# A change to a kernel

A Trainium2 kernel in Tile for eight cores. Each change is traced through the code before it is run; then its result is given, and at the end why.

## The inputs

From the reference program:

~~~python
D_MODEL = 1024
BATCH = 1
SEQ = 256
DEPTH = 2
D_SSD = D_MODEL
SSD_HEADDIM = 64
SSD_HEADS = D_SSD // SSD_HEADDIM
SSD_GROUPS = 4
HEADS_PER_GROUP = SSD_HEADS // SSD_GROUPS
SSD_STATE = 128
CHUNK = 128
CONV_WIDTH = 3
CONV_XBC = D_SSD + 2 * SSD_GROUPS * SSD_STATE
D_SC = D_MODEL
SC_GROUPS = 16
D_MIX = D_SSD + D_SC
D_FF = ((8 * D_MODEL // 3 + 255) // 256) * 256
RMS_EPS = 1e-5
DT_MIN = 1e-3
DT_MAX = 1e-1
IN_COLS = D_SSD + CONV_XBC + 2 * SSD_HEADS + 3 * D_SC
SPLIT_POINTS = (D_SSD,
                D_SSD + CONV_XBC,
                D_SSD + CONV_XBC + SSD_HEADS,
                D_SSD + CONV_XBC + 2 * SSD_HEADS,
                D_SSD + CONV_XBC + 2 * SSD_HEADS + D_SC,
                D_SSD + CONV_XBC + 2 * SSD_HEADS + 2 * D_SC)
kernel_name = 'bidir_hybrid_ssd_shortconv_convffn'
_first_inputs = setup_float32
_narrow_inputs = setup_float32
~~~

The reference program's inputs, by name, type and shape, before any split over the cores:

~~~text
x: bfloat16 [1, 256, 1024]
w_in: bfloat16 [2, 1024, 6176]
conv_xbc_w: bfloat16 [2, 3, 2048]
conv_xbc_b: bfloat16 [2, 2048]
dt_bias_f: bfloat16 [2, 16]
dt_bias_b: bfloat16 [2, 16]
a_log_f: bfloat16 [2, 16]
a_log_b: bfloat16 [2, 16]
d_skip: bfloat16 [2, 16]
ssd_norm_w: bfloat16 [2, 1024]
sc_conv_w: bfloat16 [2, 3, 1024]
w_out: bfloat16 [2, 2048, 1024]
norm1_w: bfloat16 [2, 1024]
norm2_w: bfloat16 [2, 1024]
w_ffn_up: bfloat16 [2, 1024, 5632]
ffn_conv_w: bfloat16 [2, 3, 5632]
ffn_conv_b: bfloat16 [2, 5632]
w_ffn_down: bfloat16 [2, 2816, 1024]
final_norm_w: bfloat16 [1024]
~~~

## The kernel

This version passes the check below. Parts that the changes do not touch are left out, as marked.

~~~python
import numpy as np
import ml_dtypes
import concourse.bass as bass
import concourse.tile as tile
from concourse import mybir
F32 = mybir.dt.float32
BF = mybir.dt.bfloat16
ACT = mybir.ActivationFunctionType
OP = mybir.AluOpType
ALL8 = ("core_a", "core_b", "hbm")
L = 256
EPS = 1e-5
DFF = 2816
FC = 352
TW = (128, 128, 96)
LNEXP = "natural_log_exp_and_others"
EXPTANH = "exp_and_others"
SILU = "silu_and_others"
def input_shard_spec():
    return {
        "w_out": (None, None, ALL8),
        "w_ffn_down": (None, None, ALL8),
# ... lines 23 to 32 left out
def kernel(tc: tile.TileContext, ins: dict, outs: list) -> None:
# ... lines 34 to 45 left out
    ):
        def bank(name, dt=F32, w=512):
            return ps.tile([128, w], dt, name=name, tag="bank")
        xt = sb.tile([128, 2, 1024], BF, name="xt")
        eye = sb.tile([128, 128], BF, name="eye")
        nc.scalar.dma_start(out=eye[:], in_=eye_d[:])
        n1r = sb.tile([8, 128], BF, name="n1r")
# ... lines 53 to 57 left out
        cst = sb.tile([128, 512], BF, name="cst")
        ident = eye[:]
        upm, lom, aft, bef = [cst[:, 128 * i : 128 * i + 128] for i in range(4)]
        vr = sb.tile([8, 128], BF, name="vr")
        hr = sb.tile([2, 10], BF, name="hr")
        selt = sb.tile([128, 2, 256], BF, name="selt")
        def load_heads(eng, js):
            names = ("dt_bias_f", "dt_bias_b", "a_log_f", "a_log_b", "d_skip")
            for j in js:
                eng.dma_start(out=hr[:, 2 * j : 2 * j + 2], in_=ins[names[j]][:, :])
        load_heads(nc.gpsimd, (0, 1))
        R8 = sb.tile([8, 1216], BF, name="R8")
        nc.vector.memset(R8[:, 384:512], 0.0)
        Rb = sb.tile([128, 384], BF, name="Rb")
# ... lines 72 to 74 left out
        def bc_view(a):
            return a[:, 1024:2048].rearrange("r (j c) -> r j c", j=2)[:, :, bass.ds(bco, 128)]
        ones_b = sb.tile([128, 256], BF, name="ones_b")
        nc.vector.memset(ones_b[:], 1.0)
        eps = sb.tile([128, 1], F32, name="eps")
        nc.vector.memset(eps[:], EPS)
        nc.vector.memset(Rb[:], 0.0)
        rawBC = sb.tile([128, 2, 258], BF, name="rawBC")
        xraw = sb.tile([128, 258], BF, name="xraw")
        ucv = sb.tile([128, 258], BF, name="ucv")
        rawF = [sb.tile([128, 2, 258], BF, name=f"rawF{t}") for t in range(3)]
# ... lines 86 to 106 left out
        W = [{}, {}]
        def load(l, names, after=None):
            d = W[l]
            wi = w_in[l].rearrange("(k p) c -> p k c", p=128)
            offs = {
                "B": (sp // 2) * 128 + 2048,
                "C": (sp // 2) * 128 + 2560,
                "xs": sp * 128 + 1024,
                "z": sp * 128,
                "c": sp * 128 + 4128,
                "v": sp * 128 + 5152,
                "b": sp * 128 + 3104,
            }
            todo = []
            for name in names:
                name, _, part = name.partition(".")
                k0, k1 = map(int, part.split("-")) if part else (0, 8)
                ks = slice(k0, k1)
                if name == "dt":
                    t = sb.tile([128, 8, 32], BF, name=f"w_dt{l}")
                    todo.append((t[:], wi[:, :, 3072:3104]))
                elif name in offs:
                    t = d[name] if k0 else sb.tile([128, 8, 128], BF, name=f"w_{name}{l}")
                    todo.append((t[:, ks], wi[:, ks, bass.ds(offs[name], 128)]))
                elif name == "out":
                    t = sb.tile([128, 16, 128], BF, name=f"w_out{l}")
                    wo = ins["w_out"][l].rearrange("(k p) c -> p k c", p=128)
                    todo += [(t[:, 0:8], wo[:, 0:8]), (t[:, 8:16], wo[:, 8:16])]
                elif name in ("upg", "upu"):
                    g = int(name == "upu")
                    if "up" not in d:
                        d["up"] = sb.tile([128, 2, 8, FC], BF, name=f"w_up{l}")
                    t = d["up"]
                    wu = ins["w_ffn_up"][l].rearrange("(k p) c -> p k c", p=128)
                    todo.append((t[:, g, ks], wu[:, ks, bass.ds(sp * FC + g * DFF, FC)]))
                elif name == "dn":
                    t = sb.tile([128, 8, 3, 128], BF, name=f"w_dn{l}")
                    wd = ins["w_ffn_down"][l]
                    todo.append(
                        (
                            t[:, :, 0:2, :].rearrange("p r t c -> p r (t c)"),
                            wd.rearrange("(r f) c -> r (f c)", r=8)[:, 0 : 256 * 128].rearrange(
                                "r (p q) -> p r q", p=128
                            ),
                        )
                    )
                    todo.append((t[0:96, :, 2], wd.rearrange("(r f) c -> f r c", r=8)[256:352]))
                d[name] = t
            for dst, src in todo:
                i = nc.sync.dma_start(out=dst, in_=src)
                if after is not None:
                    tc.add_manual_dep(
                        i.ins,
                        after.ins.name,
                        mybir.DependencyInfo(mybir.DependencyClass.Sync, mybir.DependencyReason.DATA),
                        reason="weight load paced behind the exchanges",
                    )
                    after = None
        load(0, ("B",))
        load(0, ("dt",))
        load_heads(nc.sync, (2, 3, 4))
        load(0, ("C",))
        nc.sync.dma_start(out=R8[0:6, 128:384].rearrange("r (j c) -> r j c", j=2), in_=bc_view(cw))
        nc.sync.dma_start(out=Rb[0:2, 128:384].rearrange("r (j c) -> r j c", j=2), in_=bc_view(cb))
        load(0, ("xs",))
        nc.sync.dma_start(out=R8[0:6, 0:128], in_=cw[:, bass.ds(sp * 128, 128)])
        nc.sync.dma_start(out=Rb[0:2, 0:128], in_=cb[:, bass.ds(sp * 128, 128)])
        load(0, ("z",))
        nc.sync.dma_start(out=vr[0:2, :], in_=ins["ssd_norm_w"][:, :])
        nc.sync.dma_start(out=R8[0:6, 384:512], in_=ins["sc_conv_w"].rearrange("l t c -> (l t) c"))
        load(0, ("c",))
        nc.sync.dma_start(out=vr[2:4, :], in_=ins["norm2_w"][:, :])
        def ffn_taps(r0, src):
            n = src.shape[0]
            nc.sync.dma_start(
                out=R8[r0 : r0 + n, 512:1216].rearrange("r (g c) -> r g c", g=2),
                in_=src.rearrange("r (g c) -> r g c", g=2)[:, :, bass.ds(sp * FC, FC)],
            )
        ffn_taps(0, ins["ffn_conv_w"].rearrange("l t c -> (l t) c"))
        load(0, ("v",))
        ffn_taps(6, ins["ffn_conv_b"])
        load(0, ("b", "out", "upg.0-4"))
        gp = nc.gpsimd.partition_id()
        fwb = sb.tile([128, 128], BF, name="fwb")
        nc.gpsimd.dma_start(out=fwb[:], in_=ins["final_norm_w"][:].unsqueeze(0).broadcast_to([128, 128]))
        nc.gpsimd.dma_start(out=vr[4:6, :], in_=ins["norm1_w"][:, bass.ds(gp * 128, 128)])
        gpar = [sb.tile([128, 8, 2], F32, name=f"gpar{l}") for l in range(2)]
        ysc_g = [sb.tile([128, 2, 8, 128], BF, name="yscg")] * 2
        yss_g = [sb.tile([128, 8, L], BF, name="yssg")] * 2
        h_g = [sb.tile([128, 2, 8, 128], BF, name=f"hg{l}") for l in range(3)]
        hpar = [sb.tile([8, L], BF, name=f"hpar{l}") for l in range(3)]
        act_g = [
            [sb.tile([TW[t], 8, L] if t < 2 else [TW[t], 2, 8, 128], BF, name=f"actg{t}") for t in range(3)]
        ] * 2
        fin_g = [sb.tile([128, 8, 128], BF, name=f"fin_g{c}") for c in range(2)]
        fin_s = [sb.tile([128, 8, 1], F32, name=f"fin_s{c}") for c in range(2)]
        shared = [*gpar, ysc_g[0], yss_g[0], *h_g, *hpar, *act_g[0], *fin_g, *fin_s]
        with tc.collective(replica_groups=groups, shared_outs=[t[:] for t in shared], sems=40) as cc:
            semi = iter(cc.sems)
            order = tc.manual_schedule()
            order.__enter__()
            dmy = pe.tile([128, 512], F32, name="dmy")
            def warm(n):
                for _ in range(n):
                    nc.tensor.matmul(dmy[:, 0:L], ones_b[:, 0:128], ones_b[:], start=True, stop=True)
            def gather(dst, src, pat="R p f -> S p R f"):
                s = next(semi)
                n = cc.remote_dma_broadcast_einops(dst, src, remote_sem=s, repeat=pat)
                cc.wait_inc(s, n, acquire=[dst])
            mk = sb.tile([1, 16], F32, name="mk")
            mki = iter(range(16))
            def mark():
                i = next(mki)
                return nc.gpsimd.memset(mk[:, i : i + 1], 0.0)
            def gather_row(dst, src):
                gather(dst, src, "R p f -> S (R p) f")
            def sumsq(name, src, dst_par):
                sq = w2.tile([128, L], BF, name=name + "_sq", tag="sq")
                for c in range(2):
                    hs = slice(128 * c, 128 * c + 128)
                    nc.scalar.activation(sq[:, hs], src[:, hs], ACT.Square)
                p = bank(name + "_sp")
                nc.tensor.matmul(p[:, 0:L], ones_b[:, 0:128], sq[:], start=True, stop=True)
                row = w2.tile([1, L], BF, name=name + "_row", tag="row")
                i = nc.vector.tensor_copy(row[:], p[0:1, 0:L])
                gather_row(dst_par[:], row[:])
                return i
            def rstd_mm(name, par, lhs, cols=False):
                p = bank(name + "_p")
                nc.tensor.matmul(p[:, 0:L], lhs, par[:], start=True, stop=True)
                if cols:
                    for c in range(2):
                        nc.tensor.matmul(
                            p[:, L + c : L + c + 1],
                            par[:, 128 * c : 128 * c + 128],
                            ones_b[0:8, 0:1],
                            start=True,
                            stop=True,
                        )
                return p
            def rstd_act(name, p, width, n=L):
                ln = w2.tile([128, 258], F32, name=name + "_ln", tag="rln")
                nc.scalar.activation(ln[:, 0:n], p[:, 0:n], ACT.Ln, scale=1.0 / width, bias=eps[:])
                r = w2.tile([128, 258], F32, name=name + "_r", tag="rr")
                nc.scalar.activation(r[:, 0:n], ln[:, 0:n], ACT.Exp, scale=-0.5)
                return r, ln
            vp = nc.vector.partition_id()
            warm(11)
            ss = sb.tile([128, 2], F32, name="ss")
            sqx = wk.tile([128, 1024], BF, name="sqx")
            nT = sb.tile([128, 8, L], BF, name="nT")
            pts = []
            for i in range(4):
# ... lines 260 to 269 left out
                if i == 0:
                    n1p = bank("n1p", BF, 128)
                    nc.tensor.transpose(n1p[:, 0:8], n1r[:], ident[0:8, 0:8])
                    n1w = sb.tile([128, 8], F32, name="n1w")
                    nc.vector.tensor_copy(n1w[:], n1p[:, 0:8])
                    for k in range(4):
                        nc.scalar.activation(
                            nT[:, k, 0:128], pt[:, 128 * k : 128 * k + 128], ACT.Copy, scale=n1w[:, k : k + 1]
                        )
                    nc.scalar.activation(sqx[:], xt[:, 1], ACT.Square, accum_out=ss[:, 1:2])
# ... lines 280 to 287 left out
            lss = sb.tile([128, 2], F32, name="lss")
            nc.scalar.activation(lss[:], ss[:], ACT.Ln, scale=1.0 / 1024, bias=eps[:])
            rs0 = sb.tile([128, 2], F32, name="rs0")
            nc.scalar.activation(rs0[:], lss[:], ACT.Exp, scale=-0.5)
            rsh = sb.tile([128, 2, 2], BF, name="rsh")
            nc.vector.tensor_copy(rsh[:, 0], rs0[:])
            nc.vector.tensor_tensor(rsh[:, 1], rs0[:], rsh[:, 0], OP.subtract)
            cvT = sb.tile([128, 4, 6], F32, name="cvT")
            fT = sb.tile([128, 2, 3, 8], F32, name="fT")
            dg = sb.tile([128, 2, 4, 3, 128], BF, name="dg")
            dI = sb.tile([128, 2, 2, 128], BF, name="dI")
            fdg = sb.tile([128, 2, 3, 3, 128], BF, name="fdg")
            def taps(dst, specs):
                p = bank("tp", BF, 64)
                for i, s in enumerate(specs):
                    n = s.shape[1]
                    nc.tensor.transpose(p[0:n, 8 * i : 8 * i + 6], s, ident[0:6, 0:6])
                nc.vector.tensor_copy(dst, p[:, 0 : 8 * len(specs)].rearrange("p (n f) -> p n f", f=8)[:, :, 0:6])
# ... lines 306 to 320 left out
            def make_dg(l, js, eng):
                for j in js:
                    diag(eng, dg[:, l, j], cvT[:, j, 3 * l : 3 * l + 3])
            def make_dI(l, eng):
                diag(eng, dI[:, l], dsk[:, l])
            def make_fdg(l, eng, gt):
                for g, t in gt:
                    n = TW[t]
                    diag(eng, fdg[0:n, g, t, :, 0:n], fT[0:n, g, t, 3 * l : 3 * l + 3])
            FG = [(0, 0), (0, 1), (1, 0), (0, 2), (1, 1), (1, 2)]
            pf = sb.tile([128, 6], F32, name="pf")
            h = sb.tile([128, L], F32, name="h0")
            def vec_params():
                p = bank("vp", BF, 16)
                nc.tensor.transpose(p[:, 0:6], vr[0:6], ident[0:6, 0:6])
                nc.vector.tensor_copy(pf[:], p[:, 0:6])
                nc.vector.tensor_scalar(pf[:, 0:2], pf[:, 0:2], 0.5, None, OP.mult)
                taps(cvT[:, 3:4], [R8[0:6, 384:512]])
                make_dg(0, (3,), nc.gpsimd)
            def ffn_params():
                p = bank("tpf", BF, 64)
                for g in range(2):
                    for t in range(3):
                        o = 512 + FC * g
                        s = R8[:, o + t : o + 256 : 2] if t < 2 else R8[:, o + 256 : o + 352]
                        nc.tensor.transpose(p[0 : TW[t], 24 * g + 8 * t : 24 * g + 8 * t + 8], s, ident[0:8, 0:8])
                pv = p[:, 0:48].rearrange("p (g t f) -> p g t f", g=2, t=3)
                nc.vector.tensor_copy(fT[:, :, 0:2], pv[:, :, 0:2])
                nc.vector.tensor_copy(fT[0:96, :, 2], pv[0:96, :, 2])
            def residual_input():
                p = bank("xsT", BF, 256)
                for c in range(2):
                    nc.tensor.transpose(p[:, 128 * c : 128 * c + 128], xs_sl[:, c], ident)
                return p
            for l in range(2):
                w = W[l]
                def nk(k, c=None, nT=nT, l=l):
                    if l == 0:
                        return nT[:, k] if c is None else nT[:, k, 128 * c : 128 * c + 128]
                    return nT[:, :, k] if c is None else nT[:, c, k]
                def proj(p, name, w=w, c=None):
                    for k in range(8):
                        nc.tensor.matmul(p, w[name][:, k], nk(k, c), start=k == 0, stop=k == 7)
                def two(t):
                    return t[:].rearrange("p (n f) -> p n f", n=2)
# ... lines 366 to 370 left out
                def my_dt(c, pdt=pdt):
                    v = pdt[:, 32 * c : 32 * c + 32].rearrange("p (j h) -> p j h", j=2)
                    return v[:, :, bass.ds(vp * 2, 2)]
                def proj_dt(c, w=w):
                    for k in range(8):
                        nc.tensor.matmul(
                            pdt[:, 32 * c : 32 * c + 32], nk(k, c), w["dt"][:, k], start=k == 0, stop=k == 7
                        )
                if l == 0:
# ... lines 380 to 382 left out
                    for ll in range(2):
                        nc.tensor.matmul(hp[:, 10 * ll : 10 * ll + 10], selt[0:2, ll, 0:128], hr[:], start=True, stop=True)
                    pr = bank("r0p")
                    for c in range(2):
                        for i in range(2):
                            nc.tensor.matmul(
                                pr[:, 128 * c : 128 * c + 128],
                                rsh[:, i, c : c + 1].broadcast_to([128, 128]),
                                ident,
                                start=i == 0,
                                stop=i == 1,
                            )
                    rstd = w2.tile([128, 258], F32, name="rstd0", tag="rr")
                    rcol = rs0
                    rsq = w2.tile([128, L], F32, name="rsq0", tag="rsq")
                    hb = sb.tile([128, 2, 10], F32, name="hb")
                    nc.vector.tensor_copy(hb[:], hp[:, 0:20].rearrange("p (l c) -> p l c", l=2))
                    xb = wk.tile([128, 2, 4], F32, name="xb")
# ... lines 401 to 411 left out
                    nx = wk.tile([128, 2, 4], F32, name="nx")
                    nc.vector.scalar_tensor_tensor(nx[:], xb[:], -1.0, xb[:], OP.mult, OP.min)
                    nA = sb.tile([128, 2, 4], F32, name="nA")
                    nc.scalar.copy(rstd[:, 0:L], pr[:, 0:L])
                    warm(2)
                    nc.vector.tensor_tensor(rawBC[:, 0, 1:257], pB[:, 0:L], rstd[:, 0:L], OP.mult)
                    proj(pC[:, 0:L], "C")
                else:
                    proj_dt(0)
                    proj(pB[:, 0:128], "B", c=0)
                    proj_dt(1)
                    proj(pB[:, 128:L], "B", c=1)
                    pr = rstd_mm("r1", hpar[1], ones_b[0:8, 0:128], cols=True)
                    rstd, ln1 = rstd_act("r1", pr, 1024, 258)
                    rcol = rstd[:, L:258]
                    rsq = w2.tile([128, L], F32, name="rsq1", tag="rsq")
                    for c in range(2):
                        proj(pC[:, 128 * c : 128 * c + 128], "C", c=c)
                if l == 1:
                    xb = wk.tile([128, 2, 4], F32, name="xb")
# ... lines 432 to 440 left out
                    nx = wk.tile([128, 2, 4], F32, name="nx")
                    nc.vector.scalar_tensor_tensor(nx[:], xb[:], -1.0, xb[:], OP.mult, OP.min)
                ex = wk.tile([128, 2, 4], F32, name="ex")
                nc.scalar.activation(ex[:], nx[:], ACT.Exp)
                lg = wk.tile([128, 2, 4], F32, name="lg")
# ... lines 446 to 451 left out
                dt = wk.tile([128, 2, 4], F32, name="dt")
                nc.vector.scalar_tensor_tensor(dt[:], xb[:], 0.0, lg[:], OP.max, OP.add)
                av = wk.tile([128, 2, 4], BF, name="av")
                nc.vector.scalar_tensor_tensor(
                    av[:], dt[:], -1.0, nA[:, l].unsqueeze(1).broadcast_to([128, 2, 4]), OP.mult, OP.mult
                )
                aup = wk.tile([128, 2, 2, 2, 128], BF, name="aup")
                def mk_aup(g):
                    (nc.vector if g == 0 else nc.gpsimd).tensor_tensor(
                        aup[:, g],
                        (upm if g == 0 else lom).unsqueeze(1).unsqueeze(1).broadcast_to([128, 2, 2, 128]),
                        av[:, :, 2 * g : 2 * g + 2].rearrange("p c h -> p h c").unsqueeze(3).broadcast_to([128, 2, 2, 128]),
                        OP.mult,
                    )
                mk_aup(1)
                dt8 = wk.tile([128, 2, 4], F32, name="dt8")
                nc.gpsimd.tensor_scalar(dt8[:], dt[:], 0.125, None, OP.mult)
                nc.vector.tensor_tensor(rawBC[:, 1, 1:257], pC[:, 0:L], rstd[:, 0:L], OP.mult)
                if l == 0:
                    dsk = sb.tile([128, 2, 2], F32, name="dsk")
                    nc.gpsimd.tensor_scalar(dsk[:], hb[:, :, 8:10], 0.5, None, OP.mult)
                    make_dI(0, nc.gpsimd)
                tBC = wk.tile([128, 2, L], F32, name="tBC")
                BC = wk.tile([128, 2, L], BF, name="BC")
# ... lines 476 to 509 left out
                ea = wk.tile([128, 4], F32, name="ea")
                nc.scalar.activation(ea[:], pcv[1][:, L : L + 4], ACT.Exp)
                wo = wk.tile([128, 2, 2], F32, name="wo")
# ... lines 513 to 516 left out
                E = wk.tile([128, 3, 2, 2, 128], BF, name="E")
                def diag_decay(g):
                    v = bank("vd")
                    nc.tensor.matmul(v[:], aft if g == 0 else bef, aup[:, g], start=True, stop=True)
                    nc.scalar.activation(
                        E[:, g], v[:].rearrange("p (h c f) -> p h c f", h=2, c=2), ACT.Exp
                    )
                def off_decay():
                    v = bank("voff")
                    for g in range(2):
                        nc.tensor.matmul(
                            v[:, 256 * g : 256 * g + 256], ones_b[:, 0:128], aup[:, g, :, 1 - g], start=True, stop=True
                        )
                    return v
                def off_exp(v):
                    nc.scalar.activation(
                        E[:, 2].rearrange("p h c f -> p c h f"),
                        v[:].rearrange("p (c h f) -> p c h f", c=2, h=2),
                        ACT.Exp,
                    )
# ... lines 537 to 544 left out
                tx = wk.tile([128, 256], F32, name="tx")
                nc.scalar.activation(tx[:], pcx[:, 0:L], ACT.Tanh, scale=0.5)
                xk = wk.tile([128, 2, 128], BF, name="xk")
# ... lines 548 to 550 left out
                xd = wk.tile([128, 2, 2, 2, 64], BF, name="xd")
# ... lines 552 to 558 left out
                xo = wk.tile([128, 2, 2, 64], BF, name="xo")
# ... lines 560 to 574 left out
                scs = wk.tile([128, 3, 2, 128], BF, name="scs")
# ... lines 576 to 591 left out
                M = wk.tile([128, 3, 2, 2, 128], BF, name="M")
# ... lines 593 to 599 left out
                zr = wk.tile([128, L], F32, name="zr")
                nc.vector.tensor_tensor(zr[:], pz[:, 0:L], rstd[:, 0:L], OP.mult)
                tz = wk.tile([128, L], F32, name="tz")
                nc.scalar.activation(tz[:], zr[:], ACT.Tanh, scale=0.5)
                nc.vector.tensor_tensor(
                    M[:, 2], E[:, 2], scs[:, 2].unsqueeze(1).broadcast_to([128, 2, 2, 128]), OP.mult
                )
                if l == 0:
                    xs_sl = wk.tile([128, 2, 128], BF, name="xs_sl")
                    nc.gpsimd.tensor_copy(xs_sl[:], xt[:, :, bass.ds(gp * 128, 128)])
                    ffn_params()
                    make_fdg(0, nc.gpsimd, FG[1:3])
                else:
                    make_fdg(1, nc.gpsimd, FG[3:])
                sz = wk.tile([128, L], F32, name="sz")
                nc.vector.scalar_tensor_tensor(sz[:], tz[:], 1.0, zr[:], OP.add, OP.mult)
                pc = bank("pc")
                def proj_c(ks, w=w):
                    for k in ks:
                        nc.tensor.matmul(pc[:, 0:L], w["c"][:, k], nk(k), start=k == 0, stop=k == 7)
                proj_c(range(5))
                y = bank("y")
                for hh in range(2):
                    for c in range(2):
                        o = y[64 * hh : 64 * hh + 64, 128 * c : 128 * c + 128]
                        q = 1 - c
                        nc.tensor.matmul(o, xk[:, c, 64 * hh : 64 * hh + 64], dI[:, l, hh], start=True, stop=False)
                        nc.tensor.matmul(o, xd[:, 0, c, hh], M[:, 0, hh, c], start=False, stop=False)
                        nc.tensor.matmul(o, xd[:, 1, c, hh], M[:, 1, hh, c], start=False, stop=False)
                        nc.tensor.matmul(o, xo[:, q, hh], M[:, 2, hh, q], start=False, stop=True)
                y2 = wk.tile([128, L], F32, name="y2")
                nc.vector.tensor_tensor(y2[:], y[:, 0:L], sz[:], OP.mult)
                yw = wk.tile([128, L], BF, name="yw")
                nc.vector.tensor_scalar(yw[:], y2[:], pf[:, l : l + 1], None, OP.mult)
                sq = w2.tile([128, L], BF, name="gsq", tag="sq")
                nc.scalar.activation(sq[:], y2[:], ACT.Square)
                nc.scalar.preload_act_table_set(LNEXP)
                proj_c(range(5, 8))
                pv = bank("pv")
                for k in range(8):
                    if k == 5:
                        pg = bank("pg")
                        for c in range(2):
                            nc.tensor.matmul(
                                pg[:, c : c + 1], sq[:, 128 * c : 128 * c + 128], ones_b[:, 0:1], start=True, stop=True
                            )
                        gcol = w2.tile([128, 2], F32, name="gcol", tag="gcol")
                        igc = nc.vector.tensor_copy(gcol[:], pg[:, 0:2])
                        gather(gpar[l][:], gcol[:])
                        gather(yss_g[l][:], yw[:])
                        load(l, ("upg.4-6",) if l == 0 else ("upg.0-2",), igc)
                    nc.tensor.matmul(pv[:, 0:L], w["v"][:, k], nk(k), start=k == 0, stop=k == 7)
                csb = wk.tile([128, L], BF, name="csb")
                nc.vector.tensor_tensor(csb[:], pc[:, 0:L], rsq[:], OP.mult)
                nc.vector.tensor_tensor(ucv[:, 1:257], pv[:, 0:L], csb[:], OP.mult)
                pb = bank("pb")
                proj(pb[:, 0:L], "b")
                def group_rms(l=l):
                    gs = wk.tile([128, 2, 4], F32, name="gs")
                    nc.vector.tensor_reduce(
                        gs[:],
                        gpar[l][:].rearrange("p (g r) c -> p c g r", r=2),
                        axis=mybir.AxisListType.X,
                        op=OP.add,
                    )
                    gl = wk.tile([128, 8], F32, name="gl")
                    nc.scalar.activation(
                        gl[:], gs[:].rearrange("p c g -> p (c g)"), ACT.Ln, scale=1.0 / 1024, bias=eps[:]
                    )
                    gr = wk.tile([128, 8], BF, name="gr")
                    nc.scalar.activation(gr[:], gl[:], ACT.Exp, scale=-0.5)
                    return gr
                if l == 1:
                    gr = group_rms()
                pcs = bank("csc")
                for t in range(3):
                    nc.tensor.matmul(pcs[:, 0:L], dg[:, l, 3, t], ucv[:, t : t + L], start=t == 0, stop=t == 2)
                if l == 0:
                    gr = group_rms()
                    make_fdg(0, nc.scalar, FG[:1])
                bsb = wk.tile([128, L], F32, name="bsb")
                nc.vector.tensor_tensor(bsb[:], pb[:, 0:L], rstd[:, 0:L], OP.mult)
                for c in range(2):
                    ys = w2.tile([128, 128], BF, name="ys", tag="ys")
                    hs = slice(128 * c, 128 * c + 128)
                    iys = nc.vector.tensor_tensor(ys[:], pcs[:, hs], bsb[:, hs], OP.mult)
                    gather(ysc_g[l][:, c], ys[:])
                load(l, ("upg.6-8", "upu.0-2") if l == 0 else ("upg.2-6",), iys)
                if l == 0:
                    h0p = residual_input()
                rg = wk.tile([128, 4, L], BF, name="rg")
                prg = {}
                for gs in ((0,), (2, 3), (1,)):
                    p = bank("prg")
                    for i, g in enumerate(gs):
                        prg[g] = p[:, L * i : L * i + L]
                        for c in range(2):
                            nc.tensor.matmul(
                                p[:, L * i + 128 * c : L * i + 128 * c + 128],
                                gr[:, 4 * c + g : 4 * c + g + 1].broadcast_to([128, 128]),
                                ident,
                                start=True,
                                stop=True,
                            )
                    if gs[0] != 0:
                        nc.scalar.copy(
                            rg[:, gs[0] : gs[-1] + 1],
                            p[:, 0 : L * len(gs)].rearrange("p (g f) -> p g f", f=L),
                        )
                yn = wk.tile([128, 8, L], BF, name="yn")
                for g in (0, 2, 3, 1):
                    nc.vector.tensor_tensor(
                        yn[:, 2 * g : 2 * g + 2],
                        yss_g[l][:, 2 * g : 2 * g + 2],
                        (prg[0] if g == 0 else rg[:, g]).unsqueeze(1).broadcast_to([128, 2, L]),
                        OP.mult,
                    )
                if l == 0:
                    nc.vector.tensor_copy(h[:], h0p[:])
                    make_fdg(0, nc.scalar, FG[3:5])
                    make_fdg(0, nc.gpsimd, FG[5:])
                def residual(pp, h, hsc, wcol, name, dst, par, early=None):
                    h2 = sb.tile([128, L], F32, name=name)
                    for c in range(2):
                        hs = slice(128 * c, 128 * c + 128)
                        hw = w2.tile([128, 128], BF, name=name + "w", tag="hw")
                        ihw = nc.vector.scalar_tensor_tensor(
                            hw[:], pp[c][:, 0:128], pf[:, wcol : wcol + 1], hsc[:, hs], OP.mult, OP.add
                        )
                        gather(dst[:, c], hw[:])
                        nc.vector.tensor_tensor(h2[:, hs], pp[c][:, 0:128], h[:, hs], OP.add)
                    if early:
                        load(*early, ihw)
                    warm(5)
                    return h2, sumsq(name, h2, par)
                def scaled(h, wcol):
                    t = wk.tile([128, L], F32, name="hsc")
                    nc.vector.tensor_scalar(t[:], h[:], pf[:, wcol : wcol + 1], None, OP.mult)
                    return t
                hsc = scaled(h, 2 + l)
                po = [bank("po0"), bank("po1")]
                def outp(c, ks):
                    for k in ks:
                        src = yn[:, k % 8, 128 * c : 128 * c + 128] if k < 8 else ysc_g[l][:, c, k % 8]
                        nc.tensor.matmul(
                            po[c][:, 0:128], w["out"][:, k], src, start=k == 0, stop=k == (3 if c == 0 else 15)
                        )
                warm(2)
                for k in (0, 4, 6):
                    for c in range(2):
                        outp(c, range(k, k + 2))
                outp(0, range(8, 16))
                outp(0, range(2, 4))
                outp(1, range(2, 4))
                outp(1, range(8, 16))
                h, irow = residual(po, h, hsc, 2 + l, f"hm{l}", h_g[l], hpar[2 * l], (0, ("upu.2-6",)) if l == 0 else (1, ("upg.6-8",)))
                load(l, ("upu.6-8", "dn") if l == 0 else ("upu.0-4", "upu.4-8", "dn"), irow)
                if l == 0:
                    load(1, ("dt", "B"))
                    make_dI(1, nc.gpsimd)
                    make_dg(1, (1, 2, 0), nc.gpsimd)
                pu, pc2 = {}, {}
                if l == 0:
                    hsc = scaled(h, 5)
                else:
                    hp2 = wk.tile([128, 2, L], BF, name="hp2")
                    nc.vector.tensor_copy(hp2[:, 0], h[:])
                    nc.vector.tensor_tensor(hp2[:, 1], h[:], hp2[:, 0], OP.subtract)
                def up(t, g, c=None, ks=range(8), w=w, l=l):
                    n = TW[t]
                    if not c and ks[0] == 0:
                        pu[t, g] = bank("pu")
                    o = pu[t, g][0:n, 0:L] if c is None else pu[t, g][0:n, 128 * c : 128 * c + 128]
                    for k in ks:
                        lhs = w["up"][:, g, k, t:256:2] if t < 2 else w["up"][:, g, k, 256:352]
                        rhs = h_g[l][:, :, k] if c is None else h_g[l][:, c, k]
                        nc.tensor.matmul(o, lhs, rhs, start=k == 0, stop=k == 7)
                def ev(t, g):
                    n = TW[t]
                    nc.vector.tensor_tensor(
                        rawF[t][0:n, g, 1:257], pu[t, g][0:n, 0:L], r2[0:n, 0:L], OP.mult
                    )
                def conv(t, g, l=l):
                    n = TW[t]
                    pc2[t, g] = bank("cu")
                    for k in range(3):
                        nc.tensor.matmul(
                            pc2[t, g][0:n, 0:L],
                            fdg[0:n, g, t, k, 0:n],
                            rawF[t][0:n, g, k : k + L],
                            start=k == 0,
                            stop=k == 2,
                        )
                def act(t, l=l):
                    n = TW[t]
                    sg = w2.tile([128, L], F32, name="sg", tag="sg")
# ... lines 796 to 798 left out
                    for c in range(2 if t == 2 else 1):
                        hs = slice(128 * c, 128 * c + 128) if t == 2 else slice(0, L)
                        at = w2.tile([128, L], BF, name="at", tag="at2" if t == 2 else "at")
                        iat = nc.vector.scalar_tensor_tensor(
                            at[0:n, hs],
                            (pch[c][0:n, 0:128] if t == 2 else pc2[t, 1][0:n, hs]),
                            fT[0:n, 1, t, 6 + l : 7 + l],
                            sg[0:n, hs],
                            OP.add,
                            OP.mult,
                        )
                        gather(act_g[l][t][:, c] if t == 2 else act_g[l][t][:], at[0:n, hs])
                    if l == 0 and t == 2:
                        load(1, ("C.0-4",), iat)
                    if l == 0 and t == 0:
                        make_dg(1, (3,), nc.gpsimd)
                pd = []
                def down(t, c, rs=range(8), w=w, l=l, pd=pd):
                    for r in rs:
                        src = act_g[l][t][:, c, r] if t == 2 else act_g[l][t][:, r, 128 * c : 128 * c + 128]
                        wt = w["dn"][0 : TW[t], r, t]
                        lhs, rhs = (wt, src) if l == 0 else (src, wt)
                        nc.tensor.matmul(
                            pd[c][:, 0:128], lhs, rhs, start=l == 0 and t == 0 and r == 0, stop=t == 2 and r == 7
                        )
                def residual_in(c, pd=pd):
                    for i in range(2):
                        nc.tensor.matmul(
                            pd[c][:, 0:128], hp2[:, i, 128 * c : 128 * c + 128], ident, start=i == 0, stop=False
                        )
                puh, pch = [], []
                def up21(c, ks=range(8), w=w, l=l, puh=puh):
                    if ks[0] == 0:
                        puh.append(bank("puh"))
                    def mm(a, b, k, rhs):
                        nc.tensor.matmul(
                            puh[c][0:96, a:b], w["up"][:, 1, k, 256:352], rhs, start=k == 0, stop=k == 7
                        )
                    for k in ks:
                        if c == 0:
                            mm(0, 128, k, h_g[l][:, 0, k])
                        else:
                            mm(0, 126, k, h_g[l][:, 1, k, 2:128])
                    if c == 0 and ks[-1] == 7:
                        for k in range(8):
                            mm(128, 130, k, h_g[l][:, 1, k, 0:2])
                def ev21(c, puh=puh):
                    a, b = ((0, 130), (130, 256))[c]
                    nc.vector.tensor_tensor(
                        rawF[2][0:96, 1, 1 + a : 1 + b], puh[c][0:96, 0 : b - a], r2[0:96, a:b], OP.mult
                    )
                def conv21(c, pch=pch):
                    pch.append(bank("cuh"))
                    for k in range(3):
                        nc.tensor.matmul(
                            pch[c][0:96, 0:128],
                            fdg[0:96, 1, 2, k, 0:96],
                            rawF[2][0:96, 1, 128 * c + k : 128 * c + k + 128],
                            start=k == 0,
                            stop=k == 2,
                        )
                if l == 0:
                    for c in range(2):
                        up(0, 0, c)
                        up(1, 0, c)
                else:
                    for ks in (range(6), range(6, 8)):
                        for t in range(3):
                            up(t, 0, 0, ks)
                    for t in range(3):
                        up(t, 0, 1)
                pr2 = rstd_mm(f"r2{l}", hpar[2 * l], ones_b[0:8, 0:128])
                r2, _ = rstd_act(f"r2{l}", pr2, 1024)
                nc.scalar.preload_act_table_set(SILU)
                if l == 0:
                    up(2, 0)
                up(0, 1)
                for t, g in ((0, 0), (1, 0), (0, 1), (2, 0)):
                    ev(t, g)
                conv(0, 0)
                conv(1, 0)
                conv(0, 1)
                act(0)
                up(1, 1)
                ev(1, 1)
                conv(2, 0)
# ... lines 885 to 890 left out
                ev21(1)
                pd += [bank("pd0"), bank("pd1")]
                if l == 1:
                    residual_in(0)
# ... lines 895 to 897 left out
                conv21(1)
                act(2)
                nc.scalar.preload_act_table_set(LNEXP)
                for t, c in ((0, 1), (1, 0), (2, 0), (1, 1), (2, 1)):
                    down(t, c)
                if l == 0:
                    h, irow = residual(pd, h, hsc, 5, "hf0", h_g[2], hpar[1], (1, ("C.4-8",)))
                    load(1, ("xs", "z", "c", "v", "b", "out"), irow)
                    nT = h_g[2]
                    make_fdg(1, nc.gpsimd, FG[:3])
            res = xt
            ov = out[0].rearrange("(c p) d -> p c d", p=128)
            fr = wk.tile([128, 2], F32, name="fr_s")
            def fin_out(c):
                ot = w2.tile([128, 128], BF, name="ot", tag="ot")
                sqf = w2.tile([128, 128], BF, name="sqf", tag="sqf")
                fs = w2.tile([128, 1], F32, name="fs", tag="fs")
                nc.scalar.activation(sqf[:], pd[c][:, 0:128], ACT.Square, accum_out=fs[:])
                nc.vector.tensor_tensor(ot[:], pd[c][:, 0:128], fwb[:], OP.mult)
                gather(fin_s[c][:], fs[:])
                gather(fin_g[c][:], ot[:])
            def fin_rms(c):
                ft = w2.tile([128, 1], F32, name="ft", tag="ft")
                nc.vector.tensor_reduce(ft[:], fin_s[c][:, :, 0], axis=mybir.AxisListType.X, op=OP.add)
                fl = w2.tile([128, 1], F32, name="fl", tag="fl")
                nc.scalar.activation(fl[:], ft[:], ACT.Ln, scale=1.0 / 1024, bias=eps[:])
                nc.scalar.activation(fr[:, c : c + 1], fl[:], ACT.Exp, scale=-0.5)
            def fin_scale(c, n):
                g = fin_g[c][:].rearrange("p r f -> p (r f)")
                nc.vector.tensor_scalar(res[:, c, 0:n], g[:, 0:n], fr[:, c : c + 1], None, OP.mult)
                if n < 1024:
                    nc.scalar.activation(res[:, c, n:], g[:, n:], ACT.Copy, scale=fr[:, c : c + 1])
                (nc.sync if c == 0 else nc.scalar).dma_start(out=ov[:, c], in_=res[:, c])
            fin_out(0)
# ... lines 932 to 935 left out
            fin_scale(1, 704)
            order.__exit__(None, None, None)
~~~

## The check

Each version is built for the chip and then run in the instruction-level simulator with its race detector on. The run must end, and the outputs must be finite and agree with the reference within bounds. A version can fail by a data race, a semaphore race, a deadlock, NaN or inf, wrong values, a read of memory that it has not written, or a refusal by the build. The simulator fills memory that was never written with NaN and refuses most reads of bytes that still belong to an earlier tile. Tile gives a tile its slot at its first write; tiles of one tag take their slots in the order in which the code first writes them, while other ready work may be reordered; a deadlock over slots is found when the kernel is built. The race detector takes semaphore waits and drains, with what follows from them, as order. Queue order serves between TensorE's matmuls and transposes, except in the row-tile case below; on another engine it does not order a compute instruction's write after an earlier compute instruction's read, whatever the distance. It also counts as data races, when nothing orders them, two engines on one PSUM bank and 32-partition quadrant, reads included; two matmuls from different row tiles of one tiling mode into one bank and quadrant; and two Pool instructions in which different Q7 cores both read or both write the same 16 partitions, the cores being counted from each operand's start partition. A wait on an engine's compute instruction covers its earlier compute instructions. Most reads of SBUF or PSUM bytes last written under another tensor's name are refused, padding included.

## Change 1, to the kernel above

~~~diff
--- before.py
+++ after.py
@@ -185,14 +185,14 @@
         ffn_taps(0, ins["ffn_conv_w"].rearrange("l t c -> (l t) c"))
         load(0, ("v",))
         ffn_taps(6, ins["ffn_conv_b"])
-        load(0, ("b", "out", "upg.0-4"))
+        load(0, ("b", "out", "upg.0-3"))
         gp = nc.gpsimd.partition_id()
         fwb = sb.tile([128, 128], BF, name="fwb")
         nc.gpsimd.dma_start(out=fwb[:], in_=ins["final_norm_w"][:].unsqueeze(0).broadcast_to([128, 128]))
         nc.gpsimd.dma_start(out=vr[4:6, :], in_=ins["norm1_w"][:, bass.ds(gp * 128, 128)])
         gpar = [sb.tile([128, 8, 2], F32, name=f"gpar{l}") for l in range(2)]
         ysc_g = [sb.tile([128, 2, 8, 128], BF, name="yscg")] * 2
-        yss_g = [sb.tile([128, 8, L], BF, name="yssg")] * 2
+        yss_g = [sb.tile([128, 2, 8, 128], BF, name="yssg")] * 2
         h_g = [sb.tile([128, 2, 8, 128], BF, name=f"hg{l}") for l in range(3)]
         hpar = [sb.tile([8, L], BF, name=f"hpar{l}") for l in range(3)]
         act_g = [
@@ -225,12 +225,14 @@
                 for c in range(2):
                     hs = slice(128 * c, 128 * c + 128)
                     nc.scalar.activation(sq[:, hs], src[:, hs], ACT.Square)
-                p = bank(name + "_sp")
-                nc.tensor.matmul(p[:, 0:L], ones_b[:, 0:128], sq[:], start=True, stop=True)
-                row = w2.tile([1, L], BF, name=name + "_row", tag="row")
-                i = nc.vector.tensor_copy(row[:], p[0:1, 0:L])
-                gather_row(dst_par[:], row[:])
-                return i
+                def send():
+                    p = bank(name + "_sp")
+                    nc.tensor.matmul(p[:, 0:L], ones_b[:, 0:128], sq[:], start=True, stop=True)
+                    row = w2.tile([1, L], BF, name=name + "_row", tag="row")
+                    i = nc.vector.tensor_copy(row[:], p[0:1, 0:L])
+                    gather_row(dst_par[:], row[:])
+                    return i
+                return send
             def rstd_mm(name, par, lhs, cols=False):
                 p = bank(name + "_p")
                 nc.tensor.matmul(p[:, 0:L], lhs, par[:], start=True, stop=True)
@@ -418,6 +420,8 @@
                     proj(pC[:, 0:L], "C")
                 else:
                     proj_dt(0)
+                    irow = send_sumsq()
+                    load(1, ("xs.4-8", "z", "c", "v", "b", "out"), irow)
                     proj(pB[:, 0:128], "B", c=0)
                     proj_dt(1)
                     proj(pB[:, 128:L], "B", c=1)
@@ -645,9 +649,10 @@
                             )
                         gcol = w2.tile([128, 2], F32, name="gcol", tag="gcol")
                         igc = nc.vector.tensor_copy(gcol[:], pg[:, 0:2])
+                        gather(yss_g[l][:, 0], yw[:, 0:128])
                         gather(gpar[l][:], gcol[:])
-                        gather(yss_g[l][:], yw[:])
-                        load(l, ("upg.4-6",) if l == 0 else ("upg.0-2",), igc)
+                        gather(yss_g[l][:, 1], yw[:, 128:L])
+                        load(l, ("upg.3-6",) if l == 0 else ("upg.0-2",), igc)
                     nc.tensor.matmul(pv[:, 0:L], w["v"][:, k], nk(k), start=k == 0, stop=k == 7)
                 csb = wk.tile([128, L], BF, name="csb")
                 nc.vector.tensor_tensor(csb[:], pc[:, 0:L], rsq[:], OP.mult)
@@ -676,7 +681,6 @@
                     nc.tensor.matmul(pcs[:, 0:L], dg[:, l, 3, t], ucv[:, t : t + L], start=t == 0, stop=t == 2)
                 if l == 0:
                     gr = group_rms()
-                    make_fdg(0, nc.scalar, FG[:1])
                 bsb = wk.tile([128, L], F32, name="bsb")
                 nc.vector.tensor_tensor(bsb[:], pb[:, 0:L], rstd[:, 0:L], OP.mult)
                 for c in range(2):
@@ -684,9 +688,13 @@
                     hs = slice(128 * c, 128 * c + 128)
                     iys = nc.vector.tensor_tensor(ys[:], pcs[:, hs], bsb[:, hs], OP.mult)
                     gather(ysc_g[l][:, c], ys[:])
-                load(l, ("upg.6-8", "upu.0-2") if l == 0 else ("upg.2-6",), iys)
+                load(l, ("upg.6-8",) if l == 0 else ("upg.2-8",), iys)
                 if l == 0:
                     h0p = residual_input()
+                def scaled(h, wcol):
+                    t = wk.tile([128, L], F32, name="hsc")
+                    nc.scalar.activation(t[:], h[:], ACT.Copy, scale=pf[:, wcol : wcol + 1])
+                    return t
                 rg = wk.tile([128, 4, L], BF, name="rg")
                 prg = {}
                 for gs in ((0,), (2, 3), (1,)):
@@ -706,19 +714,26 @@
                             rg[:, gs[0] : gs[-1] + 1],
                             p[:, 0 : L * len(gs)].rearrange("p (g f) -> p g f", f=L),
                         )
-                yn = wk.tile([128, 8, L], BF, name="yn")
-                for g in (0, 2, 3, 1):
-                    nc.vector.tensor_tensor(
-                        yn[:, 2 * g : 2 * g + 2],
-                        yss_g[l][:, 2 * g : 2 * g + 2],
-                        (prg[0] if g == 0 else rg[:, g]).unsqueeze(1).broadcast_to([128, 2, L]),
-                        OP.mult,
-                    )
-                if l == 0:
-                    nc.vector.tensor_copy(h[:], h0p[:])
+                yn = wk.tile([128, 2, 8, 128], BF, name="yn")
+                def norm_y(c, gs):
+                    hs = slice(128 * c, 128 * c + 128)
+                    for g in gs:
+                        nc.vector.tensor_tensor(
+                            yn[:, c, 2 * g : 2 * g + 2],
+                            yss_g[l][:, c, 2 * g : 2 * g + 2],
+                            (prg[0][:, hs] if g == 0 else rg[:, g, hs]).unsqueeze(1).broadcast_to([128, 2, 128]),
+                            OP.mult,
+                        )
+                norm_y(0, (0, 2, 3, 1))
+                if l == 0:
+                    nc.scalar.copy(h[:], h0p[:])
+                hsc = scaled(h, 2 + l)
+                norm_y(1, (0, 2))
+                if l == 0:
+                    make_fdg(0, nc.scalar, FG[:1])
                     make_fdg(0, nc.scalar, FG[3:5])
                     make_fdg(0, nc.gpsimd, FG[5:])
-                def residual(pp, h, hsc, wcol, name, dst, par, early=None):
+                def residual(pp, h, hsc, wcol, name, dst, par, early=None, mid=None):
                     h2 = sb.tile([128, L], F32, name=name)
                     for c in range(2):
                         hs = slice(128 * c, 128 * c + 128)
@@ -727,35 +742,27 @@
                             hw[:], pp[c][:, 0:128], pf[:, wcol : wcol + 1], hsc[:, hs], OP.mult, OP.add
                         )
                         gather(dst[:, c], hw[:])
+                        if c == 0 and mid:
+                            mid()
                         nc.vector.tensor_tensor(h2[:, hs], pp[c][:, 0:128], h[:, hs], OP.add)
                     if early:
                         load(*early, ihw)
-                    warm(5)
                     return h2, sumsq(name, h2, par)
-                def scaled(h, wcol):
-                    t = wk.tile([128, L], F32, name="hsc")
-                    nc.vector.tensor_scalar(t[:], h[:], pf[:, wcol : wcol + 1], None, OP.mult)
-                    return t
-                hsc = scaled(h, 2 + l)
                 po = [bank("po0"), bank("po1")]
                 def outp(c, ks):
                     for k in ks:
-                        src = yn[:, k % 8, 128 * c : 128 * c + 128] if k < 8 else ysc_g[l][:, c, k % 8]
+                        src = yn[:, c, k % 8] if k < 8 else ysc_g[l][:, c, k % 8]
                         nc.tensor.matmul(
-                            po[c][:, 0:128], w["out"][:, k], src, start=k == 0, stop=k == (3 if c == 0 else 15)
+                            po[c][:, 0:128], w["out"][:, k], src, start=k == 0, stop=k == 15
                         )
                 warm(2)
-                for k in (0, 4, 6):
-                    for c in range(2):
-                        outp(c, range(k, k + 2))
-                outp(0, range(8, 16))
-                outp(0, range(2, 4))
-                outp(1, range(2, 4))
-                outp(1, range(8, 16))
-                h, irow = residual(po, h, hsc, 2 + l, f"hm{l}", h_g[l], hpar[2 * l], (0, ("upu.2-6",)) if l == 0 else (1, ("upg.6-8",)))
-                load(l, ("upu.6-8", "dn") if l == 0 else ("upu.0-4", "upu.4-8", "dn"), irow)
-                if l == 0:
-                    load(1, ("dt", "B"))
+                for c in range(2):
+                    outp(c, range(2))
+                    outp(c, range(4, 8))
+                    outp(c, range(2, 4))
+                    outp(c, range(8, 16))
+                h, send_sumsq = residual(po, h, hsc, 2 + l, f"hm{l}", h_g[l], hpar[2 * l], (0, ("upu.0-4",)) if l == 0 else (1, ("upu.0-2",)), lambda: norm_y(1, (3, 1)))
+                if l == 0:
                     make_dI(1, nc.gpsimd)
                     make_dg(1, (1, 2, 0), nc.gpsimd)
                 pu, pc2 = {}, {}
@@ -809,8 +816,9 @@
                         )
                         gather(act_g[l][t][:, c] if t == 2 else act_g[l][t][:], at[0:n, hs])
                     if l == 0 and t == 2:
+                        load(1, ("C.4-8",), iat)
+                    if l == 0 and t == 0:
                         load(1, ("C.0-4",), iat)
-                    if l == 0 and t == 0:
                         make_dg(1, (3,), nc.gpsimd)
                 pd = []
                 def down(t, c, rs=range(8), w=w, l=l, pd=pd):
@@ -857,21 +865,18 @@
                             start=k == 0,
                             stop=k == 2,
                         )
-                if l == 0:
-                    for c in range(2):
-                        up(0, 0, c)
-                        up(1, 0, c)
-                else:
-                    for ks in (range(6), range(6, 8)):
-                        for t in range(3):
-                            up(t, 0, 0, ks)
-                    for t in range(3):
-                        up(t, 0, 1)
+                for c in range(2):
+                    up(0, 0, c)
+                    up(1, 0, c)
+                    if c == 0:
+                        irow = send_sumsq()
+                        load(l, ("upu.4-8", "dn") if l == 0 else ("upu.2-6", "upu.6-8", "dn"), irow)
+                        if l == 0:
+                            load(1, ("dt", "B"))
+                up(2, 0)
                 pr2 = rstd_mm(f"r2{l}", hpar[2 * l], ones_b[0:8, 0:128])
                 r2, _ = rstd_act(f"r2{l}", pr2, 1024)
                 nc.scalar.preload_act_table_set(SILU)
-                if l == 0:
-                    up(2, 0)
                 up(0, 1)
                 for t, g in ((0, 0), (1, 0), (0, 1), (2, 0)):
                     ev(t, g)
@@ -901,8 +906,7 @@
                 for t, c in ((0, 1), (1, 0), (2, 0), (1, 1), (2, 1)):
                     down(t, c)
                 if l == 0:
-                    h, irow = residual(pd, h, hsc, 5, "hf0", h_g[2], hpar[1], (1, ("C.4-8",)))
-                    load(1, ("xs", "z", "c", "v", "b", "out"), irow)
+                    h, send_sumsq = residual(pd, h, hsc, 5, "hf0", h_g[2], hpar[1], (1, ("xs.0-4",)))
                     nT = h_g[2]
                     make_fdg(1, nc.gpsimd, FG[:3])
             res = xt
~~~

### Trace

1. Hunks in the diff's order.
- `upg.0-4` becomes `upg.0-3`: the first slice of tile `w_up0`.
- `yss_g` goes from `[128, 8, L]` to `[128, 2, 8, 128]`: same bytes, the column half now outermost.
- `sumsq` returns a closure `send` holding the bank, matmul, `row` copy and `gather_row`. The squares stay at the call.
- Layer 1 calls `send_sumsq()` after `proj_dt(0)`, then loads `xs.4-8` and the rest.
- `yw` is sent as two gathers, one on each side of the `gpar` gather.
- `make_fdg(0, nc.scalar, FG[:1])` moves down; weight slices are re-cut.
- `scaled` moves up and to ScalarE.
- `yn` becomes `[128, 2, 8, 128]`; `norm_y(c, gs)` writes it in three calls; `h` is copied by ScalarE.
- `residual` gains `mid` and loses `warm(5)`.
- `outp` runs all of half 0, then all of half 1; `residual` gets `lambda: norm_y(1, (3, 1))`.
- `C` loads swap places; the `up` order is shared by both layers; the send moves between the halves.
- `hf0` takes `xs.0-4` as its early load.

2. Do the weight slices cover all eight k, with the tile created first? Layer 0 upg is 0-3, 3-6, 6-8. Layer 0 upu is 0-4 (early, in `residual`) and 4-8. Layer 1 upg is 0-2, 2-8, and upu is 0-2, 2-6, 6-8. `C.0-4` now comes at `act(0)` and `C.4-8` at `act(2)`, so `d[name] if k0` finds the tile. `xs.0-4` comes at the end of layer 0 and `xs.4-8` in layer 1. Each is traced before its projection. `iat` is set by the loop before either `C` load. Covered.

3. Do the semaphores suffice? Before the change each layer uses gpar 1, yss 1, ysc 2, residual 2, sumsq 1 and act 4, which is 11. Two layers give 22, `hf0` adds 3, and two `fin_out` calls add 4, making 29. The split of `yw` adds one per layer: 31. `sems=40` holds that.

4. Do the gather shapes agree? `yss_g[l][:, 0]` is [128, 8, 128] and `yw[:, 0:128]` is [128, 128], the form that `gather(ysc_g[l][:, c], ys[:])` has. Each half gets its own semaphore and its own `acquire=[dst]`. `norm_y` reads `yss_g[l][:, c, 2*g : 2*g+2]`, which is [128, 2, 128], against a [128, 128] factor broadcast to [128, 2, 128]. The shapes match, and for g = 0 the only PSUM input is `prg[0]`.

5. Can the deferred `send` lose its `sq`? The tag "sq" is next written by `gsq`, which comes after both sends: the hm send lies inside the `up` loop, and the hf0 send lies right after layer 1's `proj_dt(0)`. `send` is called before `rstd_mm` reads `hpar[2 * l]`, and before `rstd_mm("r1", hpar[1], ...)`. `irow` is the VectorE copy, so the manual dependency has a real instruction to point to. This closes.

6. Could the moved bank first-writes deadlock? First writes now run pu(0,0), pu(1,0), the sum bank, pu(2,0), pr2, pu(0,1). The sum bank is freed by the `row` copy, and pr2 by `rstd_act`. In that stretch at most six are held beyond ones being released, and none of these waits for a bank that a later line must free. The pool's size is among the left-out lines, so a complete count cannot be formed; the printed order shows no cycle.

7. Are the ScalarE moves legal? `nc.scalar.activation(t[:], h[:], ACT.Copy, scale=pf[:, ...])` takes a [128, 1] pointer scale, which the Trainium skill's page on ScalarE activation LUTs allows. `nc.scalar.copy(h[:], h0p[:])` reads PSUM, which ScalarE may. `h` is written before `scaled(h, 2 + l)` is traced. `fdg` for `FG[:1]` is still produced before `conv(0, 0)`.

8. Is every part of `yn` written before `outp` reads it? The group-to-k map is `2 * g : 2 * g + 2`: g0 is k 0-1, g1 is k 2-3, g2 is k 4-5, g3 is k 6-7. Calls in traced order for layer 0:
- `norm_y(0, (0, 2, 3, 1))` writes `yn[:, 0, 0:8]`, all of half 0.
- `norm_y(1, (0, 2))` writes `yn[:, 1, 0:2]` and `yn[:, 1, 4:6]`.
- `for c in range(2)` with c = 0: k 0-1, 4-7, 2-3, 8-15. The source is `yn[:, 0, k]` for k below 8, all written.
- c = 1: `outp(c, range(2))` reads `yn[:, 1, 0:2]`, written. `outp(c, range(4, 8))` reads k 4 and 5, written, then `yn[:, 1, 6]` and `yn[:, 1, 7]`, with no write so far. `outp(c, range(2, 4))` reads `yn[:, 1, 2:4]`, no write so far.
- Only then is `residual(po, ...)` called, and in it `if c == 0 and mid: mid()` runs `norm_y(1, (3, 1))`, which writes `yn[:, 1, 6:8]` and `yn[:, 1, 2:4]`.

9. Could the scheduler still put those writes first? Dependencies are found per instruction as the code is traced. The matmul at k = 6 finds no earlier writer of `yn[:, 1, 6]`, so it gets no read-after-write edge. The later VectorE write finds an earlier reader and gets a write-after-read edge: it must wait for the matmul. The order is thus fixed the wrong way round, and `tc.manual_schedule()` adds nothing that would turn it. The lambda is not called at its definition; the only call is inside `residual`.

10. What do those bytes hold? `yn` has its slot since `norm_y(0, ...)`, but in layer 0 nothing under that name has written `yn[:, 1, 6:8]` or `yn[:, 1, 2:4]`. They are either never-written NaN bytes or bytes last written under another tile, and either read fails. The accumulation into `po[1]` would then carry NaN into `hw`, `h_g[0]` and everything after, but the read itself comes first.

11. Remaining places. The reused `yss_g`: the layer 1 send needs peers' `act` and `hf0` gathers, which on each peer follow its `norm_y(1, (3, 1))` on VectorE, so the overwrite is ordered after the read. `stop=k == 15` agrees with the new order, which ends at k = 15 for both halves, and `start=k == 0` opens each; `po0` and `po1` are separate banks. `warm(5)` carried no wait that others use. `act` is partly left out and nothing rests on its hidden lines.

12. Weighing: the only fault found is certain on every schedule. In layer 0 the half-1 output projection reads `yn[:, 1, 6]` before any write of it, because the write is traced inside `residual`. NaN would be a consequence of that read. The forecast is a failure by a read of memory not yet written.

Verdict before the run: it reads memory that it has not written, or goes out of bounds (chance of passing: 4 in 100).

### Result

The version read memory that it had not written, or went out of bounds.

~~~text
concourse.bass_interp.WorkerFailure: Worker process crashed during simulation: 1 (exit code 1), 2 (exit code 1), 3 (exit code 1), 4 (exit code 1), 5 (exit code 1), 6 (exit code 1), 7 (exit code 1), 8 (exit code 1)
Worker 1 raised RuntimeError: Attempt to read data for sbuf tensor yn_581 (id: 105) accessed memory that's uninitialized
(The other workers' errors are in this exception's `raised`, and on stderr.)
~~~

## Trying a fix

Steps 8 to 10 found this fault: the message's `yn`, read uninitialized on all eight workers, is layer 0's `yn[:, 1, 6]`. A repair must trace the half-1 matmuls for k 6, 7, 2 and 3 after `norm_y(1, (3, 1))`; here that call stays behind half 0's send.

~~~diff
--- before.py
+++ after.py
@@ -757,10 +757,16 @@
                         )
                 warm(2)
-                for c in range(2):
-                    outp(c, range(2))
-                    outp(c, range(4, 8))
-                    outp(c, range(2, 4))
-                    outp(c, range(8, 16))
-                h, send_sumsq = residual(po, h, hsc, 2 + l, f"hm{l}", h_g[l], hpar[2 * l], (0, ("upu.0-4",)) if l == 0 else (1, ("upu.0-2",)), lambda: norm_y(1, (3, 1)))
+                outp(0, range(2))
+                outp(0, range(4, 8))
+                outp(0, range(2, 4))
+                outp(0, range(8, 16))
+                outp(1, range(2))
+                outp(1, range(4, 6))
+                def finish_half():
+                    norm_y(1, (3, 1))
+                    outp(1, range(6, 8))
+                    outp(1, range(2, 4))
+                    outp(1, range(8, 16))
+                h, send_sumsq = residual(po, h, hsc, 2 + l, f"hm{l}", h_g[l], hpar[2 * l], (0, ("upu.0-4",)) if l == 0 else (1, ("upu.0-2",)), finish_half)
                 if l == 0:
                     make_dI(1, nc.gpsimd)
~~~

Every half-1 matmul now follows the write of its `yn` slice, and `po[1]` is complete before `residual` reads it at c = 1. VectorE reads `po[0]` while TensorE fills `po[1]`, which is another bank, and the new waits form no cycle. No tile, bank or semaphore is added. The main risk is a second fault that the early crash hid, such as a bank order that rests on left-out lines or a race around the deferred sums. Chance of passing: 85 in 100.

The patched version passed the check.

The run confirms that tracing `norm_y(1, (3, 1))` before half 1's reads of k 6, 7, 2 and 3 ends the crash, though the patched version was not run on a chip. This cures the fault. It gives up the plain two-half loop: k 8-15 of half 1, which read `ysc_g`, now stand behind the callback's writes as well. "on all eight workers" overreads "Worker 1 raised RuntimeError": eight crashed, but only worker 1's printed error names `yn`, and none gives a slice.

## Why change 1 failed

Tile derives dependencies from the access history, so a write issued later cannot feed an earlier read; it has to wait for it. Before the change, `for g in (0, 2, 3, 1)` wrote both column halves of every group ahead of the first `outp`. A chip would be harmed: the matmuls would multiply whatever SBUF held there, giving wrong sums (not run).

The trace in hindsight. Step 8 decided it, listing half 1's writes against the reads of k 6, 7 and 2, 3. The message says that bytes of `yn` were uninitialized and gives no slice; k = 6 is likely the first one met, since k 0, 1, 4 and 5 come before it and are written. Of step 10's two possibilities, either one fails. Recounted: the sends are 11 per layer before the change, 29 in all, 31 after, under `sems=40`. Step 6 gave no bank total because the pool's size is left out; its "at most six" was not shown by a count, and nothing rests on it. Two details of the trace are false, and neither bears on the verdict. Step 1 says that the `C` loads swap places; each moves one place earlier, `C.0-4` from `act(2)` to `act(0)` and `C.4-8` from the `hf0` residual to `act(2)`, as step 2 has it for their new places. Step 5 says that the tag "sq" is next written by `gsq`; after layer 0's `hm0` squares it is next written by the `hf0` squares in `sumsq`, which also come after the hm send, so its conclusion stands, and the patched version's pass agrees with that.

To carry over. When a write is moved into a callback, find where the callback is called and check, slice by slice, that every read which needs what the callback writes is issued after that call. Reads of slices written earlier, such as half 1's k 0, 1, 4 and 5 here, may stay before it.
